# A change to a kernel

A Trainium2 kernel in raw Bass. Each change is traced through the code before it is run; then its result is given, and at the end why.

## The inputs

From the reference program:

~~~python
D_MODEL = 2048
BATCH = 1
SEQ = 256
DEPTH = 1
GRID_W = 64
N_META = 16
EPS = 1e-6
NEG_INF = -1e30
NA_HEADS = 8
NA_HEAD_DIM = 128
NA_WIN_ROWS = 8
NA_WIN_COLS = 16
NA_COL_BLOCK = 16
NA_KEY_COLS = NA_COL_BLOCK + NA_WIN_COLS
MLA_HEADS = 8
MLA_Q_RANK = 512
MLA_KV_RANK = 256
MLA_NOPE_DIM = 128
MLA_ROPE_DIM = 64
MLA_V_DIM = 128
MLA_QK_DIM = MLA_NOPE_DIM + MLA_ROPE_DIM
ROPE_THETA = 10000.0
Q_BLOCK = 128
D_FF = 5632
CONV_W = 3
NA_WIDTH = NA_HEADS * NA_HEAD_DIM
MLA_WIDTH = MLA_HEADS * MLA_V_DIM
D_MIX = NA_WIDTH + MLA_WIDTH
IN_COLS = 3 * NA_WIDTH + MLA_Q_RANK + MLA_KV_RANK + MLA_ROPE_DIM
IN_SPLITS = [NA_WIDTH, 2 * NA_WIDTH, 3 * NA_WIDTH, 3 * NA_WIDTH + MLA_Q_RANK, 3 * NA_WIDTH + MLA_Q_RANK + MLA_KV_RANK]
HEAD_DIM = 128
MOBA_HEADS = 8
MOBA_BLOCK = 256
MOBA_TOPK = 3
MOBA_Q_CHUNK = 32
SB_HEADS = 8
SB_Q_BLOCK = 128
POOL_WINDOWS = (2, 4, 8, 16)
POOL_GROUPS = len(POOL_WINDOWS)
POOL_GROUP = 256
POOL_WIDTH = POOL_GROUP * POOL_GROUPS
N_BRANCH = 3
def setup_inputs(seed=0):
    out = dict(first_inputs(seed))
    for name, value in second_inputs(seed + 1).items():
        if name != "x":
            out[name + "_2"] = value
    return out
def setup_inputs(seed=0):
    import zlib
    import numpy as np
    out = dict(_drawn_inputs(seed))
    spreads = {}
    factors = {'conv_b': 8.0,
     'norm_mix_2': 6.208,
     'norm_ffn_2': 17.829,
     'pool_scale_2': 8.0,
     'norm_final_2': 7.919,
     'rel_bias_2': 4.884}
    for name, (base, spread) in spreads.items():
        noise = np.random.default_rng([zlib.crc32(name.encode()), seed]).standard_normal(out[name].shape)
        drawn = base * np.exp(spread * noise) if base else spread * noise
        out[name] = __import__('jax').numpy.asarray(drawn.astype(out[name].dtype))
    for name, factor in factors.items():
        out[name] = (out[name] * factor).astype(out[name].dtype)
    return out
~~~

## The kernel

This version passes the check below. Parts that the changes do not touch are left out, as marked.

~~~python
from contextlib import ExitStack
import numpy as np
import concourse.bass as bass
from concourse import mybir
F32 = mybir.dt.float32
F32R = mybir.dt.float32r
ACT = mybir.ActivationFunctionType
ALU = mybir.AluOpType
AX_X = mybir.AxisListType.X
P = 128
D = 2048
DB = D // P
META = 16
SEQ = 256
L = META + SEQ
Q0 = META - 2
NQ = L - Q0
QT = 3
QR = NQ // QT
# ... lines 20 to 41 left out
SQ = 32
# ... lines 43 to 61 left out
def chunks_behind(at, j=0):
    return at.n + j if isinstance(at, At) else at.i * at.chunks + (at.first.n + j)
def groups_behind(at, per, j=0):
# ... lines 65 to 75 left out
def build(nc, hT, wts, vecs, ident, ones, tril, triu, cos_sin, na_bias, moba_bias,
          inv_count, final_row, out):
    NCH = wts.shape[0]
    with ExitStack() as ctx:
        def sb(name, shape, dt=F32):
            return ctx.enter_context(nc.sbuf_tensor(name, shape, dt))
        def sem(name):
            return ctx.enter_context(nc.semaphore(name))
# ... lines 84 to 106 left out
        def at(name, offset, shape, dt=F32):
            return nc.alloc_sbuf_tensor_at(name, shape, dt, offset=arena + offset)
# ... lines 109 to 115 left out
        knope = at("knope", 47872, [P, HEADS, L])
        vmla = at("vmla", 56576, [P, HEADS, L])
        kpe_w = at("kpe_w", 56576, [P, DB, 2 * ROPE], F32R)
        qnope = at("qnope", 65280, [P, HEADS, L])
# ... lines 120 to 122 left out
        ones_r = at("ones_r", 90496, [P, P], F32R)
        tril_r = at("tril_r", 91008, [P, P], F32R)
        sbsh = at("sbsh", 91520, [P, 3 * P], F32R)
        T0 = 73984
        sq2 = at("sq2", T0, [P, 2, L])
        sq_lo = at("sq_lo", T0, [P, 2, L], F32R)
# ... lines 129 to 136 stand in the diff
        vt = at("vt", T0 + 7616, [P, 3, P])
        sx = at("sx", T0 + 9152, [P, 3, L])
        pt = at("pt", T0 + 12416, [P, 3, NQ])
        sqr = at("sqr", T0 + 12416, [ROPE, L])
        qg = at("qg", T0 + 13504, [ROPE, L])
        osq = at("osq", T0 + 14592, [P, NQ])
        oq = at("oq", T0, [P, 4, NQ])
        mq = at("mq", T0, [P, 3, SEQ])
# ... lines 145 to 158 left out
        bias2 = at("bias2", T0 + 4352, [P, 2, SEQ])
# ... lines 160 to 181 left out
        msum = at("msum", T0, [P, 4, 2, GC])
# ... lines 183 to 185 left out
        ms = at("ms", T0 - 4 * DB * SEQ, [P, 2, DB, SEQ], F32R)
# ... lines 187 to 198 left out
        aux = ctx.enter_context(nc.psum_tensor("aux", [P, 4, 512], F32))
        cos_s, sin_s, kpe, kpe_sq = (tab[:, k, :] for k in range(4))
        kpe_g = quad_b[0:ROPE, 3, :]
        raw_landed = [sem(f"raw_landed{s}") for s in range(RING)]
        hi_ready, lo_ready = sem("hi_ready"), sem("lo_ready")
        chunk_used = sem("chunk_used")
        block_done = sem("block_done")
        bank_free = sem("bank_free")
        group_out = sem("group_out")
        vec_landed, consts_landed, eps_ready = sem("vec_landed"), sem("consts_landed"), sem("eps_ready")
        gains_landed, ones_landed = sem("gains_landed"), sem("ones_landed")
        half_hi_ready = sem("half_hi_ready")
        pair_landed = [sem(f"pair_landed{b}") for b in range(DB // 2)]
        warm_ready = sem("warm_ready")
        cq_scaled = sem("cq_scaled")
        xh_ready = sem("xh_ready")
        sq_ready, sq_used = sem("sq_ready"), sem("sq_used")
        x_ready = sem("x_ready")
        ss_ready, ss_sum, rs_ready = sem("ss_ready"), sem("ss_sum"), sem("rs_ready")
        lat_hi, lat_ready, lat_sum, lat_rs = sem("lat_hi"), sem("lat_ready"), sem("lat_sum"), sem("lat_rs")
        lat_added = sem("lat_added")
        silu_in, silu_out = sem("silu_in"), sem("silu_out")
        act_hi, act_ready, act_turned = sem("act_hi"), sem("act_ready"), sem("act_turned")
        bias_landed, bias_free = sem("bias_landed"), sem("bias_free")
        tables_landed = sem("tables_landed")
        pool_step, pool_ready = sem("pool_step"), sem("pool_ready")
        tri_ready = sem("tri_ready")
        root_sum = sem("root_sum")
        yb_hi, yb_ready = sem("yb_hi"), sem("yb_ready")
        m_sum, m_hi, m_ready = sem("m_sum"), sem("m_hi"), sem("m_ready")
        last_sum, last_turned = sem("last_sum"), sem("last_turned")
# ... lines 230 to 237 stand in the diff
                self.sx, self.pt, self.vt, self.osq, self.small, self.ss = sx, pt, vt, osq, small, ss
                self.kind, self.rows, self.tiles, self.keys, self.scale = kind, rows, tiles, keys, scale
                self.nq = rows * tiles
                windows = windows or [(0, (t + 1) * rows if kind == "moba" else keys) for t in range(tiles)]
                last = max(end for _, end in windows)
                self.kt = [(k // key_rows, k, min(key_rows, last - k)) for k in range(0, last, key_rows)]
                self.s = S[kind]
                self.starts = [a for a, _ in windows]
                self.spans = [b - a for a, b in windows]
                self.kt_of = [[(kt, k - a, min(nk, b - k)) for kt, k, nk in self.kt if a <= k < b] for a, b in windows]
                if kind == "na":
                    self.kt = [(kt, k, P) for kt, k, _ in self.kt]
                    self.kt_of = [[(kt, k, P) for kt, k, _ in tiles] for tiles in self.kt_of]
            def whole(self):
                return len(set(self.spans)) == 1
            def parts(self):
                return [(slice(0, self.tiles), self.keys)] if self.whole() else \
                    [(slice(t, t + 1), n) for t, n in enumerate(self.spans)]
        NA = Att("na", QR, QT, L, P, float(P) ** -0.5, sx_na, pt_na, vt_na, osq_na, small_na, ss_na, NA_WINDOWS)
        MLA = Att("mla", QR, QT, L, KR, 1.0, sx, pt, vt, osq, small, ss)
        MOBA = Att("moba", P, SEQ // P, SEQ, P, float(P) ** -0.5, sx, pt,
# ... lines 259 to 279 left out
        WIDE_FFN = 4
        WIDE_DOWN = WIDE_FFN + 11
        WIDE_IN2 = WIDE_DOWN + 4
        WIDE_IN2S = WIDE_IN2 + 4
        WIDE_MERGEA = WIDE_IN2S + 6
        WIDE_OUT2 = WIDE_MERGEA
        assert nc.sbuf_base <= arena
# ... lines 287 to 292 stand in the diff
        def in_columns(ap):
            return ap.rearrange("p (c r) -> p c r", r=ROWS)
        def both_ends(ap):
            return ap.rearrange("p (b m) -> p b m", m=META)[:, ::NA_KEYS // META - 1, :]
        def twice(ap):
            return ap.unsqueeze(1).to_broadcast([P, 2, META])
        def flat(ap):
            return ap.rearrange("p e n -> p (e n)")
# ... lines 301 to 306 left out
        def bank(ob, n, rows=slice(0, P), first=0):
# ... lines 308 to 327 left out
        def _(sp):
# ... lines 329 to 373 left out
        def _(pool):
# ... lines 375 to 388 left out
            pool.wait_ge(MOBA.s["done"], HEADS + 1)
            pool.dma_start(tril_s[:], tril).then_inc(tables_landed, 16)
            pool.wait_ge(group_out, WIDE_MERGEA)
            pool.wait_ge(SB["done"], HEADS)
# ... lines 393 to 417 left out
        def _(act):
            def high_part(at, j):
# ... lines 420 to 423 left out
                if is_rope_keys(at, j):
                    act.activation(kpe_w[:, :, 0:ROPE], rope_keys(slot_of(at, j)), ACT.Copy).then_inc(hi_ready, 1)
                    return
                act.activation(whi[:, slot_of(at, j), :], raw[:, slot_of(at, j), :], ACT.Copy).then_inc(hi_ready, 1)
# ... lines 428 to 430 left out
            def inv_rms(dst, src, n_features, wait, wait_n, done):
# ... lines 432 to 434 left out
                act.activation(dst, dst, ACT.Exp, scale=-0.5).then_inc(done, 1)
            def residual(at, b0, gain, cols, dst_cols, chunks, evicted, done=2):
# ... lines 437 to 439 left out
                for ob in range(4):
                    act.activation(xh[:, bass.ds(b0 + ob, 1), dst_cols], h[:, bass.ds(b0 + ob, 1), cols],
                                   ACT.Copy, scale=vec[:, bass.ds(b0 + (VEC[gain] + ob), 1)]).then_inc(xh_ready, 1)
                n = cols.stop - cols.start
                act.activation(quad_b[:, :, 0:n], h[:, bass.ds(b0, 4), cols], ACT.Square).then_inc(sq_ready, 1)
            def exponentials(a, hd):
                act.wait_ge(a.s["sx"], hd + 1)
# ... lines 447 to 452 left out
                last.then_inc(a.s["exp"], 1)
            def copy_transposed(a, hd):
                act.wait_ge(a.s["pt"], hd + 1)
                r = a.kt[0][2]
                if a is not MOBA:
                    act.activation(a.pt[0:r, 0:2, 0:a.nq], aux[0:r, 0:2, 0:a.nq], ACT.Copy).then_inc(a.s["ptc"], 1)
# ... lines 459 to 461 left out
                last.then_inc(a.s["ptc"], 1)
            def copy_values_transposed(a):
                r, r2 = a.kt[0][2], a.kt[2][2]
                if a is NA:
                    act.activation(flat(a.vt), aux[:, 3, 0:3 * P], ACT.Copy).then_inc(a.s["vt"], 1)
                    return
                act.activation(flat(a.vt[0:r, 0:2, :]), aux[0:r, 3, 0:2 * P], ACT.Copy)
                act.activation(a.vt[0:r2, 2, :], aux[0:r2, 3, 2 * P:3 * P], ACT.Copy).then_inc(a.s["vt"], 1)
            def outputs(a, hd, dst, gain):
                act.wait_ge(a.s["pv"], hd + 1)
# ... lines 472 to 478 left out
            def mla_squares(hd):
# ... lines 480 to 485 left out
                last.then_inc(MLA.s["sqn"], 1)
            def mla_value_copy(hd):
                if hd == 0:
                    act.wait_ge(bank_free, 4 + 4 * (AT_KVUP.g + 3))
                act.activation(vc[:], flat(vmla[:, bass.ds(hd, 1), :]), ACT.Copy).then_inc(MLA.s["vc"], 1)
            def mla_squares_high(hd):
                act.wait_ge(MLA.s["sqa"], hd + 1)
                act.activation(sq_hi[:], sq2[:], ACT.Copy).then_inc(MLA.s["sqh"], 1)
            def mla_rope_squares(hd):
                if hd >= ROUNDED:
                    act.activation(sqr[:], flat(qrope[:, bass.ds(hd, 1), :]), ACT.Square)
                act.activation(qg[:], flat(qrope[:, bass.ds(hd, 1), :]), ACT.Copy,
                               scale=vec[0:ROPE, VEC["q_rope_g"]:VEC["q_rope_g"] + 1]).then_inc(MLA.s["sq"], 1)
            def mla_rope_high(hd):
                act.wait_ge(MLA.s["rt"], hd + 1)
                act.activation(krs[0:ROPE], krt[:], ACT.Copy)
                for half in (slice(0, ROPE), slice(ROPE, P)):
                    last = act.activation(qrh[half], sqr[:, Q0:L], ACT.Copy)
                last.then_inc(MLA.s["rh"], 1)
            def na_squares(hd):
                act.wait_ge(bank_free, 4 + 4 * (AT_QKV.g + 3 * (hd // 4) + 2))
                act.activation(sq2_na[:], qkv[:, 0:2 * HEADS, :].rearrange("p (s e) n -> p s e n", e=HEADS)
                               [:, :, hd, :], ACT.Square).then_inc(NA.s["sq"], 1)
            def na_values(hd):
# ... lines 510 to 512 left out
                act.activation(both_ends(vc_na[:, 0:NA_KEYS]), twice(v[:, 0:META]), ACT.Copy).then_inc(NA.s["vc"], 1)
# ... lines 514 to 544 left out
            for ob in range(4):
# ... lines 546 to 549 left out
                act.activation(halves(quad_a[:, ob, Q0:L]), bank(ob, NQ), ACT.Copy).then_inc(bank_free, 1)
            high_part(AT_CKV, 0)
            inv_rms(rstd[:], aux[:, 3, 0:L], D, ss_sum, 1, rs_ready)
            def latent(at, k0, blocks, gain, c0):
                act.wait_ge(bank_free, groups_behind(at, 4, 4 + 4))
                for k in range(blocks):
                    act.activation(lath[:, k0 + k, c0:L], quad_a[:, k, c0:L], ACT.Copy,
# ... lines 557 to 561 left out
            latent(AT_CQ, 0, CQB, VEC["cq_g"], Q0).then_inc(lat_hi, 1)
            high_parts(AT_CKV, CC + 1, 3)
            inv_rms(rs_a[:, Q0:L], aux[:, 3, Q0:L], CQB * P, lat_sum, 1, lat_rs)
            high_parts(AT_QUP, 2)
            latent(AT_CKV, CQB, CKVB, VEC["ckv_g"], 0)
            act.activation(kpe_g, kpe, ACT.Copy, scale=vec[0:ROPE, VEC["k_rope_g"]:VEC["k_rope_g"] + 1])
# ... lines 568 to 573 left out
            act.activation(ones_1[:], ones_s[:], ACT.Copy)
# ... lines 575 to 580 left out
            for j in range(6 * CD):
                hd, step = j // 6, j % 6
                na = hd - 4
                if step == 0:
# ... lines 585 to 587 left out
                        outputs(MLA, hd - 1, mixbh, VEC["out_g"] + HEADS)
                    mla_rope_squares(hd)
                    if na >= 0:
                        inv_rms(sq2_na[:], aux[:, 0:2, 0:L], P, NA.s["sums"], na + 1, NA.s["rs"])
                    high_part(AT_QKV, j)
                    if na >= 0:
                        na_values(na)
# ... lines 595 to 602 stand in the diff
                    if na >= 0:
                        act.wait_ge(NA.s["vtp"], na + 1)
                        copy_values_transposed(NA)
                        mla_rope_high(hd)
                        exponentials(NA, na)
                elif step == 3:
                    high_part(AT_QKV, j)
# ... lines 610 to 624 left out
            for hd in range(4, HEADS):
# ... lines 626 to 628 left out
                inv_rms(sq2_na[:], aux[:, 0:2, 0:L], P, NA.s["sums"], hd + 1, NA.s["rs"])
# ... lines 630 to 635 left out
                if hd == 4:
                    inv_rms(rs_b[:, 0:NQ], aux[:, 3, Q0:L], HEADS * P, ss_sum, 2, rs_ready)
# ... lines 638 to 640 left out
                act.wait_ge(NA.s["vtp"], hd + 1)
# ... lines 642 to 647 left out
            act.activation(osq_na[:], aux[:, 3, Q0:L], ACT.Ln, scale=1.0 / (HEADS * P), bias=eps_s[:, 0:1])
# ... lines 649 to 651 left out
            residual(AT_OUTA, 0, "ffn_g", slice(Q0, L), slice(Q0, L), CH, 1)
            with act.Fori(1, 4) as i:
                residual(Turn(AT_OUTA, i, CH, 1), i * 4, "ffn_g", slice(Q0, L), slice(Q0, L), CH, i + 1)
            def norm_in_first_group(at, k, done=0):
                high_parts(at, CD - 1, done)
                inv_rms(rstd[:], aux[:, 3, 0:L], D, ss_sum, k, rs_ready)
                high_part(at, CD - 1)
            def roots_of(sums, count):
                act.wait_ge(sums, count)
# ... lines 661 to 671 left out
            def product_high(i):
                act.wait_ge(group_out, i + (WIDE_FFN + 1))
                act.activation(acth[:, bass.ds(i * 4, 4), :], turned[:], ACT.Copy).then_inc(act_hi, 1)
# ... lines 675 to 717 left out
            def values_by_token(at, dst):
                act.wait_ge(block_done, groups_behind(at, 3, 1))
                for t in range(2):
                    if t == 1:
                        act.wait_ge(chunk_used, chunks_behind(at, CD))
                    act.activation(dst[:, :, t * P:(t + 1) * P].rearrange("p (s e) d -> p s e d", e=2), token_values(t),
                                   ACT.Copy, scale=roots[:, t:t + 1]).then_inc(bank_free, 2)
# ... lines 725 to 729 left out
            def moba_head(at, i, by_token):
                act.activation(mq[:], qkvu[:, 0:3 * HEADS, :].rearrange("p (s e) n -> p s e n", e=HEADS)
                               [:, :, bass.ds(i, 1), :].rearrange("p s e n -> p s (e n)"), ACT.Copy)\
                    .then_inc(MOBA.s["qk"], 1)
                for j in range(CD):
# ... lines 735 to 739 left out
                    elif j == 5:
                        act.wait_ge(MOBA.s["pv"], i + 1)
                        act.activation(flat(yah[:, bass.ds(i, 1), :]), aux[:, 3, 0:SEQ], ACT.Copy).then_inc(MOBA.s["out"], 1)
# ... lines 743 to 755 left out
            act.wait_ge(MOBA.s["done"], HEADS + 1)
            act.wait_ge(tables_landed, 48)
            act.activation(ones_r[:], ones_s[:], ACT.Copy)
            act.activation(tril_r[:], tril_s[:], ACT.Copy).then_inc(tri_ready, 1)
            with act.Fori(0, 4) as i:
                at = Turn(AT_MERGEA, i, CD + CH, 2)
                for j in range(CD + CH):
# ... lines 763 to 776 left out
                    elif j in (3, CD + 2):
                        act.wait_ge(SB["u"], hd + 1)
                        act.activation(sbl[:], sbz[:], ACT.Exp).then_inc(SB["exp"], 1)
                    elif step == 5:
                        act.wait_ge(SB["pv"], hd + 1)
                        act.activation(flat(ych[:, bass.ds(hd, 1), :]), aux[:, 3, 0:SEQ], ACT.Copy).then_inc(SB["out"], 1)
# ... lines 783 to 785 left out
                    if j in (2, CD):
                        act.wait_ge(SB["sp"], hd + 1)
                        act.activation(sbsh[:], sbs[:], ACT.Copy).then_inc(SB["sh"], 1)
# ... lines 789 to 810 left out
            with act.Fori(0, 3) as i:
# ... lines 812 to 814 left out
                act.activation(mh[:, bass.ds(i * 4, 4), :], turned[:], ACT.Copy).then_inc(m_hi, 1)
# ... lines 816 to 830 left out
            def turned_high(i):
                act.wait_ge(act_turned, i + 1)
                act.activation(acth[:, bass.ds(i * 4, 4), :], turned[:], ACT.Copy).then_inc(act_hi, 1)
# ... lines 834 to 864 left out
            def scaled(t, k):
                yk = y[:, t, k * GC:(k + 1) * GC]
                return act.activation(yk, yk, ACT.Copy, scale=y_root[:, t:t + 1]).then_inc(out_act, 1)
# ... lines 868 to 885 left out
        def _(dve):
            def low_part(at, j):
                j += AHEAD
                dve.wait_ge(hi_ready, chunks_behind(at, j + 1))
                if is_rope_keys(at, j):
                    dve.tensor_tensor(kpe_w[:, :, ROPE:2 * ROPE], rope_keys(slot_of(at, j)),
                                      kpe_w[:, :, 0:ROPE].bitcast(F32), ALU.subtract).then_inc(lo_ready, 1)
                    return
                dve.tensor_tensor(wlo[:, slot_of(at, j), :], raw[:, slot_of(at, j), :],
                                  whi[:, slot_of(at, j), :].bitcast(F32), ALU.subtract).then_inc(lo_ready, 1)
# ... lines 896 to 924 left out
            def turn_over(src, dst, first, last):
                for n in range(first, last):
                    a, c = n // 4 * SQ, n % 4
                    done = dve.transpose(dst[c * SQ:(c + 1) * SQ].rearrange("p e (t n) -> p t e n", t=2)[:, :, :, a:a + SQ],
# ... lines 929 to 961 left out
            def scaled_scores(a, hd, bias=None, bias_ready=None):
                R, T, K = a.rows, a.tiles, a.keys
                dve.wait_ge(a.s["scores"], hd + 1)
                if bias is None:
                    dve.tensor_reduce(a.small[0:R, 0, 0:T], aux[0:R, 0:T, 0:K], AX_X, ALU.max, negate=True)\
                        .then_inc(a.s["sx"], 1)
                    return
                dve.wait_ge(*bias_ready)
                for t, n in a.parts():
                    last = dve.scalar_tensor_tensor(a.sx[0:R, t, 0:n], aux[0:R, t, 0:n], a.scale, bias[0:R, t, 0:n],
# ... lines 972 to 974 left out
                for t, n in a.parts():
                    last = dve.tensor_reduce(a.small[0:R, 0, t], a.sx[0:R, t, 0:n], AX_X, ALU.max, negate=True)
                last.then_inc(a.s["sx"], 1)
            def probabilities(a, hd):
                R, T, K = a.rows, a.tiles, a.keys
                dve.wait_ge(a.s["exp"], hd + 1)
                dve.reciprocal(a.small[0:R, 2, 0:T], a.small[0:R, 1, 0:T])
                dve.drain()
                for t, n in enumerate(a.spans):
                    last = dve.tensor_scalar(a.sx[0:R, t, 0:n], a.sx[0:R, t, 0:n], a.small[0:R, 2, t:t + 1], None,
                                             ALU.mult)
                last.then_inc(a.s["p"], 1)
            def copy_transposed(a, hd):
                dve.wait_ge(a.s["pt"], hd + 1)
                r, q = a.kt[2][2], 2 * QR if a is NA else 0
                dve.tensor_copy(a.pt[0:r, 2, q:a.nq], aux[0:r, 2, q:a.nq]).then_inc(a.s["ptd"], 1)
            def outputs(a, hd, hi, lo, gain):
                dve.wait_ge(a.s["out"], hd + 1)
                scale = vec[:, bass.ds(hd + gain, 1)]
                if a is NA:
                    dve.scalar_tensor_tensor(lo[:, hd, 0:2], aux[:, 3, 0:2], scale, hi[:, hd, 0:2].bitcast(F32),
                                             ALU.mult, ALU.subtract)
                    dve.scalar_tensor_tensor(by_column(lo[:, hd, 2:NQ]), in_columns(aux[:, 3, 2:NQ]), scale,
                                             by_column(hi[:, hd, 2:NQ].bitcast(F32)), ALU.mult, ALU.subtract)
                else:
                    dve.scalar_tensor_tensor(flat(lo[:, bass.ds(hd, 1), 0:NQ]), aux[:, 3, 0:NQ], scale,
                                             flat(hi[:, bass.ds(hd, 1), 0:NQ]).bitcast(F32), ALU.mult, ALU.subtract)
                dve.tensor_tensor(a.ss[:, Q0:L], a.ss[:, Q0:L], a.osq[:], ALU.add).then_inc(a.s["done"], 1)
# ... lines 1003 to 1016 left out
            def add_key_rope_squares(hd):
                dve.wait_ge(MLA.s["sqn"], hd + 1)
                dve.tensor_tensor(sq2[0:ROPE, 1, :], sq2[0:ROPE, 1, :], kpe_sq, ALU.add)
            def add_query_rope_squares(hd):
                dve.wait_ge(MLA.s["sq"], hd + 1)
                dve.tensor_tensor(sq2[0:ROPE, 0, :], sq2[0:ROPE, 0, :], sqr[:], ALU.add).then_inc(MLA.s["sqa"], 1)
            def add_rope_squares(hd):
                dve.wait_ge(MLA.s["sqn"], hd + 1)
                dve.tensor_tensor(sq2[0:ROPE, 1, :], sq2[0:ROPE, 1, :], kpe_sq, ALU.add)
                dve.tensor_tensor(sq2[ROPE:P, 0, :], sq2[ROPE:P, 0, :], rope_sq, ALU.add).then_inc(MLA.s["sqa"], 1)
            def mla_squares_low(hd):
                dve.wait_ge(MLA.s["sqh"], hd + 1)
# ... lines 1029 to 1038 stand in the diff
                dve.tensor_tensor(krt[:], kpe, sq2[0:ROPE, 1, :], ALU.mult)
                dve.drain()
                dve.tensor_tensor(sqr[:, Q0:L], sqr[:, Q0:L], sq2[0:ROPE, 0, Q0:L], ALU.mult).then_inc(MLA.s["rt"], 1)
            def mla_rope_low(hd):
                dve.wait_ge(MLA.s["rh"], hd + 1)
                dve.tensor_tensor(krs[ROPE:P], krt[:], krs[0:ROPE].bitcast(F32), ALU.subtract)
                dve.tensor_tensor(qrl[0:ROPE], sqr[:, Q0:L], qrh[0:ROPE].bitcast(F32), ALU.subtract)\
                    .then_inc(MLA.s["rl"], 1)
            def na_normed(hd):
                dve.wait_ge(NA.s["rs"], hd + 1)
                q, k, rq, rk = qkv[:, hd, :], qkv[:, HEADS + hd, :], sq2_na[:, 0, :], sq2_na[:, 1, :]
                gq, gk = (vec[:, VEC[g]:VEC[g] + 1] for g in ("na_q_g", "na_k_g"))
                dve.scalar_tensor_tensor(qn_na[:, 0:2], q[:, Q0:META], gq, rq[:, Q0:META], ALU.mult, ALU.mult)
                dve.scalar_tensor_tensor(in_columns(qn_na[:, 2:NQ]), by_column(q[:, META:L]), gq, by_column(rq[:, META:L]),
                                         ALU.mult, ALU.mult)
                dve.scalar_tensor_tensor(both_ends(kn_na[:]), twice(k[:, 0:META]), gk, twice(rk[:, 0:META]),
                                         ALU.mult, ALU.mult)
                dve.scalar_tensor_tensor(in_columns(kn_na[:, META:L]), by_column(k[:, META:L]), gk, by_column(rk[:, META:L]),
                                         ALU.mult, ALU.mult).then_inc(NA.s["qk"], 1)
            dve.memset(vc[:], 0.0).then_inc(warm_ready, 1)
            dve.memset(eps_s[:], EPS)
            dve.memset(qrl[ROPE:P].bitcast(F32), 0.0)
            for q in (qnope[:, :, 0:Q0], qrope[:, :, 0:Q0], qkv[:, 0:HEADS, 0:Q0]):
                dve.memset(q, 0.0)
            dve.drain()
            dve.sem_inc(bank_free, 4)
            dve.sem_inc(eps_ready, 1)
            for a in (MLA, NA, MOBA):
                dve.sem_inc(a.s["done"], 1)
            dve.wait_ge(gains_landed, 16)
            def fold_squares(pair):
# ... lines 1070 to 1074 left out
            for j in range(CD):
                for b in (2 * j, 2 * j + 1):
                    dve.wait_ge(xh_ready, b + 1)
                    last = dve.scalar_tensor_tensor(xl[:, b, :], h[:, b, :],
                                                    vec[:, VEC["mix_g"] + b:VEC["mix_g"] + b + 1],
                                                    xh[:, b, :].bitcast(F32), ALU.mult, ALU.subtract)
# ... lines 1081 to 1097 left out
            for ob in range(4):
                last = dve.tensor_tensor(quad_a[:, ob, Q0:L], quad_a[:, ob, Q0:L], rstd[:, Q0:L], ALU.mult)
# ... lines 1100 to 1103 left out
            for k in range(CQB):
                last = dve.scalar_tensor_tensor(latl[:, k, Q0:L], quad_a[:, k, Q0:L],
                                                vec[:, VEC["cq_g"] + k:VEC["cq_g"] + k + 1],
                                                lath[:, k, Q0:L].bitcast(F32), ALU.mult, ALU.subtract)
            last.then_inc(lat_ready, 1)
            dve.tensor_tensor(quad_b[:, 0:2, Q0:L], quad_b[:, 0:2, Q0:L], quad_b[:, 2:4, Q0:L], ALU.add)
            dve.drain()
            dve.tensor_tensor(quad_b[:, 0, Q0:L], quad_b[:, 0, Q0:L], quad_b[:, 1, Q0:L], ALU.add).then_inc(lat_added, 1)
# ... lines 1112 to 1117 left out
            for part, rows in ((kpe, slice(0, ROPE)), (kpe_sq, slice(ROPE, P))):
# ... lines 1119 to 1122 left out
            for g in range(3):
# ... lines 1124 to 1130 left out
                if g < 2:
# ... lines 1132 to 1139 left out
                    if g == 0:
                        dve.wait_ge(lat_hi, 2)
                        for k in range(CKVB):
                            last = dve.scalar_tensor_tensor(latl[:, CQB + k, :], quad_a[:, k, :],
                                                            vec[:, VEC["ckv_g"] + k:VEC["ckv_g"] + k + 1],
                                                            lath[:, CQB + k, :].bitcast(F32), ALU.mult, ALU.subtract)
                        last.then_inc(lat_ready, 1)
                    continue
                for ob in range(4):
                    wait_block(at, 2, ob)
                    for half, rows in enumerate((slice(0, ROPE), slice(ROPE, P))):
                        last = dve.tensor_tensor(halves(qrope[:, 2 * ob + half, Q0:L]), bank(ob, NQ, rows),
                                                 halves(rs_a[rows, Q0:L]), ALU.mult)
                    last.then_inc(bank_free, 1)
            for g in range(4):
# ... lines 1155 to 1157 left out
                times_rms(at, 1, lambda ob: (knope if g < 2 else vmla)[:, 4 * (g % 2) + ob, :], slice(0, L), rs_b)
# ... lines 1159 to 1163 left out
            for j in range(6 * CD):
# ... lines 1165 to 1169 left out
                def evict_group():
                    if j % CD == CD - 1:
                        half, part = divmod(j // CD, 3)
                        c0 = 0 if part else Q0
                        times_rms(AT_QKV.past(j - CD + 1, j // CD), CD,
                                  lambda ob: qkv[:, part * HEADS + 4 * half + ob, c0:L], slice(c0, L))
                if step == 0:
# ... lines 1177 to 1184 left out
                    else:
                        dve.wait_ge(MLA.s["sq"], hd + 1)
# ... lines 1187 to 1191 left out
                elif step == 1:
# ... lines 1193 to 1196 left out
                    rope_first = j % CD == CD - 1 and na < 0
                    if rope_first:
                        dve.wait_ge(MLA.s["rs"], hd + 1)
                        mla_rope_normed(hd)
                    mla_normed(hd)
                    if j % CD == CD - 1 and na >= 0:
# ... lines 1203 to 1214 stand in the diff
                            dve.memset(sx_na[0:QR, t, NA.spans[t]:2 * P], 0.0)
                    if na >= 0:
                        scaled_scores(NA, na, bias, (bias_landed, (na + 1) * 16))
                        mla_rope_low(hd)
                    behind = j % CD == 0 and na >= 0
                    low_part(AT_QKV, j - 1 if behind else j)
# ... lines 1221 to 1241 left out
            def add_to_h(hd):
                dve.drain()
                hq = h[:, 4 * (hd - 4):4 * (hd - 3), Q0:L]
# ... lines 1245 to 1305 left out
            def gated_products(following, i):
# ... lines 1307 to 1316 left out
                dve.tensor_tensor(actl[:, bass.ds(i * 4, 4), :], turned[:],
                                  acth[:, bass.ds(i * 4, 4), :].bitcast(F32), ALU.subtract).then_inc(act_ready, 1)
# ... lines 1319 to 1369 left out
            def moba_head(at, i, by_token):
                for j in range(CD):
# ... lines 1372 to 1376 left out
                    elif j == 5:
                        dve.wait_ge(MOBA.s["out"], i + 1)
                        dve.tensor_tensor(flat(yal[:, bass.ds(i, 1), :]), aux[:, 3, 0:SEQ],
                                          flat(yah[:, bass.ds(i, 1), :]).bitcast(F32), ALU.subtract)\
                            .then_inc(MOBA.s["done"], 1)
# ... lines 1382 to 1395 left out
            def masked_exponentials(hd):
                dve.wait_ge(SB["exp"], hd + 1)
# ... lines 1398 to 1401 left out
            with dve.Fori(0, 4) as i:
                start = Turn(AT_MERGEA, i, CD + CH, 2)
                for j in range(CD + CH):
# ... lines 1405 to 1421 left out
                    if j in (1, CD):
                        dve.wait_ge(SB["sh"], hd + 1)
                        dve.tensor_tensor(sbsl[:], sbs[:], sbsh[:].bitcast(F32), ALU.subtract).then_inc(SB["sl"], 1)
                    elif j in (3, CD + 2):
                        dve.wait_ge(SB["cum"], hd + 1)
                        dve.tensor_tensor(sbz[:], sbz[:], aux[:, 2, 0:SBN], ALU.subtract).then_inc(SB["u"], 1)
                    elif j == 4:
                        masked_exponentials(hd)
                    elif step == 5:
                        dve.wait_ge(SB["out"], hd + 1)
                        dve.tensor_tensor(flat(ycl[:, bass.ds(hd, 1), :]), aux[:, 3, 0:SEQ],
                                          flat(ych[:, bass.ds(hd, 1), :]).bitcast(F32), ALU.subtract).then_inc(SB["done"], 1)
# ... lines 1434 to 1457 left out
            with dve.Fori(0, 3) as i:
# ... lines 1459 to 1467 left out
                dve.tensor_tensor(ml[:, bass.ds(i * 4, 4), :], turned[:], mh[:, bass.ds(i * 4, 4), :].bitcast(F32),
                                  ALU.subtract).then_inc(m_ready, 1)
# ... lines 1470 to 1496 left out
            def turned_parts(at, i):
# ... lines 1498 to 1504 left out
                dve.tensor_tensor(actl[:, bass.ds(i * 4, 4), :], turned[:], acth[:, bass.ds(i * 4, 4), :].bitcast(F32),
                                  ALU.subtract).then_inc(act_ready, 1)
# ... lines 1507 to 1575 left out
        def _(pe):
# ... lines 1577 to 1660 left out
            def transpose_probabilities(a, hd):
# ... lines 1662 to 1666 left out
                last.then_inc(a.s["pt"], 1)
            def weigh_values(a, hd):
                pe.wait_ge(a.s["ptc"], hd + 1)
                if len(a.kt) > 2:
                    pe.wait_ge(a.s["ptd"], hd + 1)
                if a is NA:
# ... lines 1673 to 1677 left out
                    product(2, 2 * QR, NQ, False, True).then_inc(a.s["pv"], 1)
# ... lines 1679 to 1683 left out
                last.then_inc(a.s["pv"], 1)
# ... lines 1685 to 1727 left out
            for _ in range(WARM):
                pe.matmul(aux[:, 0, 0:L], vc[:, 0:P], vc[:], start=True, stop=True)
# ... lines 1730 to 1738 left out
            for kt in range(DB):
                if kt == DB // 2:
                    pe.wait_ge(lat_added, 1)
                    pe.wait_ge(rs_ready, 1)
                    pe.matmul(aux[:, 3, Q0:L], ones_s[:], quad_b[:, 0, Q0:L], start=True, stop=True).then_inc(lat_sum, 1)
# ... lines 1744 to 1758 left out
            def mla_sums(hd):
                if hd < ROUNDED:
                    pe.wait_ge(MLA.s["sql"], hd + 1)
                else:
                    pe.wait_ge(MLA.s["sqa"], hd + 1)
                pe.wait_ge(MLA.s["done"], hd + 1)
                for k in range(2):
                    if hd < ROUNDED:
                        pe.matmul(aux[:, k, 0:L], ones_1[:], sq_hi[:, k, :], start=True, stop=False)
                        pe.matmul(aux[:, k, 0:L], ones_1[:], sq_lo[:, k, :], start=False, stop=True)
                    else:
                        pe.matmul(aux[:, k, 0:L], ones_s[:], sq2[:, k, :], start=True, stop=True)
                pe.wait_ge(MLA.s["vc"], hd + 1)
# ... lines 1772 to 1779 stand in the diff
                    last = pe.matmul(aux[0:QR, t, 0:L], qrl[:, t * QR:(t + 1) * QR], krs[:], start=False, stop=True)
                last.then_inc(MLA.s["scores"], 1)
            def na_sums(hd):
                pe.wait_ge(NA.s["sq"], hd + 1)
                for s in range(2):
                    last = pe.matmul(aux[:, s, 0:L], ones_s[:], sq2_na[:, s, :], start=True, stop=True)
                last.then_inc(NA.s["sums"], 1)
            def na_scores(hd):
                pe.wait_ge(NA.s["qk"], hd + 1)
                for t in range(QT):
                    a, n = NA.starts[t], NA.spans[t]
                    last = pe.matmul(aux[0:QR, t, 0:n], qn_na[:, t * QR:(t + 1) * QR], kn_na[:, a:a + n], start=True, stop=True)
                last.then_inc(NA.s["scores"], 1)
            def na_values(hd):
                pe.wait_ge(NA.s["vc"], hd + 1)
                pe.wait_ge(NA.s["done"], hd + 1)
                transpose_values(vc_na, NA.kt).then_inc(NA.s["vtp"], 1)
            for j in range(6 * CD):
# ... lines 1798 to 1803 left out
                if step == 0:
                    if na >= 0:
                        pe.wait_ge(NA.s["rs"], na + 1)
                    mla_sums(hd)
                elif step == 1 and na >= 0:
                    pe.wait_ge(MLA.s["rs"], hd + 1)
                    na_scores(na)
                    pe.wait_ge(MLA.s["vt"], hd + 1)
                    na_values(na)
                elif step == 2:
                    if na >= 0:
                        pe.wait_ge(NA.s["sx"], na + 1)
                    mla_scores(hd)
                elif step == 3 and na >= 0:
                    pe.wait_ge(MLA.s["exp"], hd + 1)
# ... lines 1819 to 1823 left out
                elif step == 5:
                    if na >= 0:
                        pe.wait_ge(NA.s["done"], na + 2)
                    if hd == HEADS - 1:
                        pe.wait_ge(MLA.s["ptc"], hd + 1)
                        pe.wait_ge(MLA.s["ptd"], hd + 1)
# ... lines 1830 to 1833 left out
            for hd in range(4, HEADS):
# ... lines 1835 to 1839 left out
                for j in range(CH):
                    chunk(at, j, CH, xq(mixbh), xq(mixbl), NQ, halfway=finish_head if j == 3 else None)
                    if j == 0:
                        na_scores(hd)
                        pe.wait_ge(MLA.s["done"], HEADS + 1)
# ... lines 1845 to 1850 left out
            for j in range(CH):
                pe.wait_ge(NA.s["done"], 2 * j + 3)
# ... lines 1853 to 1885 left out
            def moba_head(at, i, by_token):
                for j in range(CD):
# ... lines 1888 to 1891 left out
                    if j == 0:
                        pe.wait_ge(MOBA.s["qk"], i + 1)
                        pe.wait_ge(MOBA.s["done"], i + 1)
                        for t, n in enumerate(MOBA.spans):
                            last = pe.matmul(aux[:, t, 0:n], mq[:, 0, t * P:(t + 1) * P], mq[:, 1, 0:n], start=True, stop=True)
                        last.then_inc(MOBA.s["scores"], 1)
# ... lines 1898 to 1905 left out
            pe.wait_ge(MOBA.s["done"], HEADS + 1)
            pe.wait_ge(bank_free, 4 * AT_MERGEA.g + 1)
            with pe.Fori(0, 4) as i:
                start = Turn(AT_MERGEA, i, CD + CH, 2)
                for j in range(CD + CH):
# ... lines 1911 to 1931 left out
                    elif step == 5:
                        pe.wait_ge(SB["a"], hd + 1)
                        pe.matmul(aux[:, 3, 0:SEQ], sbkv[:, 1, 0:P], sbl[:, 0:SEQ], start=True, stop=False)
                        pe.matmul(aux[:, 3, P:SEQ], sbkv[:, 1, P:SEQ], sbl[:, SEQ:SBN], start=False, stop=True)\
                            .then_inc(SB["pv"], 1)
# ... lines 1937 to 2153 left out
~~~

## The check

Each version is built for the chip and then run in the instruction-level simulator with its race detector on. The run must end, and the outputs must be finite and agree with the reference within bounds. A version can fail by a data race, a semaphore race, a deadlock, NaN or inf, wrong values, a read of memory that it has not written, or a refusal by the build. The simulator fills memory that was never written with NaN and refuses most reads of bytes that still belong to an earlier tile.

## Change 1, to the kernel above

~~~diff
--- before.py
+++ after.py
@@ -129,8 +129,10 @@
         sq_hi = at("sq_hi", T0 + 9152, [P, 2, L], F32R)
         ones_1 = at("ones_1", T0 + 15648, [P, P], F32R)
         rope_sq = at("rope_sq", 90496, [P, L])[ROPE:P]
-        qn = at("qn", T0 + 2176, [P, L])
-        kn = at("kn", T0 + 3264, [P, L])
+        qk = at("qk", T0 + 2176, [P, NQ + L])
+        qn, kn = qk[:, 0:NQ], qk[:, NQ:NQ + L]
+        qk_lo = at("qk_lo", T0 + 2176, [P, NQ + L], F32R)
+        qk_hi = at("qk_hi", 34816, [P, NQ + L], F32R)
         qrh = at("qrh", T0 + 4352, [P, NQ], F32R)
         qrl = at("qrl", T0 + 5440, [P, NQ], F32R)
         vc = at("vc", T0 + 6528, [P, L])
@@ -230,8 +232,9 @@
         row_landed, y_squared, y_times_g = sem("row_landed"), sem("y_squared"), sem("y_times_g")
         half_done, half_added, half_squared = sem("half_done"), sem("half_added"), sem("half_squared")
         root_out, out_act, out_dve, stored = sem("root_out"), sem("out_act"), sem("out_dve"), sem("stored")
-        STEPS = ("sqn", "sq", "sqa", "sqh", "sql", "vc", "sums", "rs", "qk", "rt", "rh", "rl", "vtp", "vt", "scores", "sx", "exp", "p", "pt", "ptc", "ptd", "pv", "out", "done")
-        S = {k: {s: sem(f"{k}_{s}") for s in STEPS} for k in ("na", "mla", "moba")}
+        STEPS = ("sqn", "sq", "sqa", "sqh", "sql", "qkh", "qkl", "vc", "sums", "rs", "qk", "rt", "rh", "rl", "vtp", "vt", "scores", "sx", "exp", "p", "pt", "ptc", "ptd", "pv", "out", "done")
+        MLA_STEPS = ("sqn", "sqa", "sqh", "sql", "qkh", "qkl", "rt", "rh", "rl")
+        S = {k: {s: sem(f"{k}_{s}") for s in STEPS if k == "mla" or s not in MLA_STEPS} for k in ("na", "mla", "moba")}
         SB = {s: sem(f"sb_{s}") for s in ("copy", "z", "zs", "ln", "sp", "sh", "sl", "cum", "u", "exp", "a", "pv", "out", "done")}
         class Att:
             def __init__(self, kind, rows, tiles, keys, key_rows, scale, sx, pt, vt, osq, small, ss, windows=None):
@@ -287,6 +290,7 @@
         assert AT_END.n + RING == NCH
         NCONST = 2 * 16
         ROUNDED = 4
+        ROUNDED_SCORES = (0, 2, 3)
         MOBA_TURNS = ((0, 4, False), (4, 6, True), (6, HEADS, False))
         def by_column(ap):
             return ap.rearrange("p (r c) -> p c r", r=ROWS)
@@ -595,8 +599,12 @@
                 elif step == 1:
                     inv_rms(sq2[:], aux[:, 0:2, 0:L], MLA_QK, MLA.s["sums"], hd + 1, MLA.s["rs"])
                     copy_values_transposed(MLA)
+                    if hd in ROUNDED_SCORES:
+                        act.wait_ge(MLA.s["qk"], hd + 1)
+                        act.activation(qk_hi[:], qk[:], ACT.Copy).then_inc(MLA.s["qkh"], 1)
+                        mla_rope_high(hd)
                     high_part(AT_QKV, j)
-                    if na < 0:
+                    if na < 0 and hd not in ROUNDED_SCORES:
                         mla_rope_high(hd)
                 elif step == 2:
                     high_part(AT_QKV, j)
@@ -1029,10 +1037,10 @@
                 dve.tensor_tensor(sq_lo[:], sq2[:], sq_hi[:].bitcast(F32), ALU.subtract).then_inc(MLA.s["sql"], 1)
             def mla_normed(hd):
                 dve.wait_ge(MLA.s["rs"], hd + 1)
-                dve.scalar_tensor_tensor(qn[:, 0:NQ], flat(qnope[:, bass.ds(hd, 1), Q0:L]),
+                dve.scalar_tensor_tensor(qn, flat(qnope[:, bass.ds(hd, 1), Q0:L]),
                                          vec[:, VEC["q_nope_g"]:VEC["q_nope_g"] + 1], sq2[:, 0, Q0:L],
                                          ALU.mult, ALU.mult)
-                dve.scalar_tensor_tensor(kn[:], flat(knope[:, bass.ds(hd, 1), :]),
+                dve.scalar_tensor_tensor(kn, flat(knope[:, bass.ds(hd, 1), :]),
                                          vec[:, VEC["k_nope_g"]:VEC["k_nope_g"] + 1], sq2[:, 1, :],
                                          ALU.mult, ALU.mult).then_inc(MLA.s["qk"], 1)
             def mla_rope_normed(hd):
@@ -1203,12 +1211,13 @@
                         evict_group()
                     if not rope_first:
                         mla_rope_normed(hd)
-                    if rope_first:
+                    if hd in ROUNDED_SCORES:
+                        dve.wait_ge(MLA.s["qkh"], ROUNDED_SCORES.index(hd) + 1)
+                        dve.tensor_tensor(qk_lo[:], qk[:], qk_hi[:].bitcast(F32), ALU.subtract).then_inc(MLA.s["qkl"], 1)
+                    if na < 0:
                         mla_rope_low(hd)
                     if na < 0 or j % CD < CD - 1:
                         low_part(AT_QKV, j)
-                    if na < 0 and not rope_first:
-                        mla_rope_low(hd)
                 elif step == 2:
                     if na == 0:
                         for t in range(1, QT):
@@ -1772,8 +1781,16 @@
                 transpose_values(vc, MLA.kt).then_inc(MLA.s["sums"], 1)
             def mla_scores(hd):
                 pe.wait_ge(MLA.s["qk"], hd + 1)
-                for t in range(QT):
-                    pe.matmul(aux[0:QR, t, 0:L], qn[:, t * QR:(t + 1) * QR], kn[:], start=True, stop=False)
+                if hd in ROUNDED_SCORES:
+                    pe.wait_ge(MLA.s["qkl"], ROUNDED_SCORES.index(hd) + 1)
+                    for t in range(QT):
+                        q = slice(t * QR, (t + 1) * QR)
+                        pe.matmul(aux[0:QR, t, 0:L], qk_hi[:, q], qk_hi[:, NQ:NQ + L], start=True, stop=False)
+                        pe.matmul(aux[0:QR, t, 0:L], qk_hi[:, q], qk_lo[:, NQ:NQ + L], start=False, stop=False)
+                        pe.matmul(aux[0:QR, t, 0:L], qk_lo[:, q], qk_hi[:, NQ:NQ + L], start=False, stop=False)
+                else:
+                    for t in range(QT):
+                        pe.matmul(aux[0:QR, t, 0:L], qn[:, t * QR:(t + 1) * QR], kn, start=True, stop=False)
                 pe.wait_ge(MLA.s["rl"], hd + 1)
                 for t in range(QT):
                     pe.matmul(aux[0:QR, t, 0:L], qrh[:, t * QR:(t + 1) * QR], krs[:], start=False, stop=False)
~~~

### Trace

1. The hunks, in order.
- Hunk 1: `qn`, `kn` become views of one tensor `qk` [P, NQ+L] at T0+2176; new `qk_lo` (F32R, same offset) and `qk_hi` (F32R, offset 34816).
- Hunk 2: steps `qkh`, `qkl` added; NA and MOBA lose the semaphores in `MLA_STEPS`.
- Hunk 3: `ROUNDED_SCORES = (0, 2, 3)`.
- Hunk 4: ScalarE step 1 waits on `qk`, writes `qk_hi`, increments `qkh`, and runs `mla_rope_high` before `high_part` for those heads.
- Hunk 5: `mla_normed` writes the views.
- Hunk 6: VectorE step 1 waits on `qkh`, writes `qk_lo`, increments `qkl`; `mla_rope_low` moves before `low_part` for every `na < 0`.
- Hunk 7: `mla_scores` waits on `qkl` and runs three F32R matmuls per tile into `aux` banks 0 to 2.

2. Sizes. L = 272, Q0 = 14, NQ = 258, QR = 86. `qk` has 530 columns, 2120 bytes, from T0+2176 to T0+4296, below `qrh` at T0+4352 and above `sq2`, which ends at T0+2176. `kn` now starts at byte 1032 of `qk`, a multiple of 4. `qk_hi` spans 34816 to 36936, below `knope` at 47872. The tensors placed under 47872 are declared in lines that are left out, so the other occupant of those bytes is not visible.

3. Semaphores. Before: 3 × 24 = 72. After: 26 + 2 × 17 = 60, so the count falls. Does NA or MOBA look up a removed key? The printed uses of `sqn`, `sqa`, `sqh`, `sql`, `rt`, `rh`, `rl` all go through `MLA.s`. The shared helpers use `sx`, `exp`, `p`, `pt`, `ptc`, `ptd`, `pv`, `out`, `done`, `scores`, `vt`, and NA adds `sq`, `sums`, `rs`, `qk`, `vc`, `vtp`; all of these stay.

4. Loop indices. `hd, step = j // 6, j % 6` and the test `hd == HEADS - 1` give 6·CD = 48, CD = 8. Step 1 falls at j = 1, 7, 13, 19, 25, 31, 37, 43. `rope_first` needs j % 8 == 7 and na < 0: only j = 7, hd = 1. So heads 0, 2, 3 are exactly the na < 0 heads without `rope_first`. `qkh` and `qkl` take the values 1, 2, 3 at heads 0, 2, 3, and `ROUNDED_SCORES.index(hd) + 1` gives 1, 2, 3. Each wait has one producer engine and one matching increment per head.

5. Counts of `rt`, `rh`, `rl`. ScalarE calls `mla_rope_high` in the new branch for heads 0, 2, 3, under `na < 0 and hd not in ROUNDED_SCORES` for head 1, and in step 2 for heads 4 to 7: once per head. VectorE calls `mla_rope_low` under `na < 0` for heads 0 to 3 and in step 2 for heads 4 to 7. The only wait in the removed call is the one on `rh`, which the new call carries as well.

6. Can step 1 wait in a cycle at head 0 (j = 1)? ScalarE: `inv_rms` raises `rs` to 1, values copy, wait `qk` ≥ 1, `qkh` → 1, wait `rt` ≥ 1, `rh` → 1, then `high_part`. VectorE: `mla_normed` waits `rs` ≥ 1, `qk` → 1, `mla_rope_normed` gives `rt` → 1, wait `qkh` ≥ 1, `qkl` → 1, wait `rh` ≥ 1, `rl` → 1, then `low_part` waits on `hi_ready`. The chain runs rs, qk, qkh, rt, rh, hi_ready, and nothing VectorE does before `rt` needs the delayed `high_part`; `evict_group` acts only when j % CD == CD - 1, so not at j = 1. VectorE's step 0 `low_part` needs only the `high_part` of ScalarE's step 0. Heads 2 and 3 (j = 13, 19; j % 8 = 5, 3) repeat this with values 3 and 4 on `qk`, `rt`, `rh`. Head 1 keeps its order: `high_part` then `mla_rope_high` on ScalarE, `mla_rope_low` then `low_part` on VectorE. No cycle forms among the printed waits.

7. TensorE. `mla_scores` in step 2 waits on `qk`, `qkl`, `rl`, all raised in VectorE's step 1, for heads 0, 2 and 3 without a TensorE action later than `mla_sums`. For heads 0, 2 and 3 the `lo_ready` increment of step 1 comes later than before, after `rl`. The chunk calls in lines 1798 to 1803 are left out.

8. Who writes before each new read? `qk`: both `scalar_tensor_tensor` ops cover columns 0:258 and 258:530, so all 530. The increment sits on the second; the Trainium skill, in "PSUM — Partial Sum Buffer", states that the VectorE queue is strict FIFO and that an increment attached to an engine instruction fires on its completion. ScalarE reads after `qk` ≥ hd+1. `qk_hi` is fully written before `qkh`. The subtraction reads `qk`, written earlier on VectorE; the chain qk → ScalarE → `qkh` → wait orders that same-engine read by semaphore. TensorE reads `qk_hi` and `qk_lo` after `qkl`.

9. Is the in-place write sound? `qk_lo[:]` and `qk[:]` cover identical bytes with identical patterns, so each element is read and written at the same position. The Trainium skill, in "VectorE: DVE Perf Modes", limits the two-port split to single-source ops; `tensor_tensor` streams in one order. Both inputs start at partition 0, one quadrant. ScalarE's read of `qk` is complete at `qkh`. After the write the bytes hold `qk_lo`, and the rounded branch reads only `qk_lo` and `qk_hi`. Head 1 reads `qn`, `kn`, freshly rewritten by its own `mla_normed`.

10. Overwrite across heads. `mla_normed(1)` overwrites `qk_lo`, read by the head 0 matmuls. It waits on `rs` ≥ 2, which follows `sums` ≥ 2, raised by TensorE after those matmuls; the Trainium skill, in "TensorE: Matmul & The Clock Gate", states that matmuls start and end in program order. `qk_hi` at head 3 is written after `inv_rms` (`sums` ≥ 4) and `qk` ≥ 4, so after the head 2 matmuls and after VectorE's head 2 subtraction. Both overwrites are ordered.

11. Neighbours of the moved ops. `mla_rope_high` writes `krs`, `qrh` after `rt` ≥ hd+1, which follows `rs` and so the previous head's score matmuls. `mla_rope_low` reads `krt`, `sqr` through rt → rh. Neither touches PSUM, so no bank conflict is added.

12. PSUM and values. Each tile t has its own bank, 86 partitions × 272 columns, under 512. `start=True` is only on the first matmul per bank, and the rope matmuls then accumulate and stop. Both operands are F32R SBUF tensors, written under an F32R name by ScalarE or VectorE; moving offsets 258 and widths 272, 86 are whole elements. The sum is hi·hi + hi·lo + lo·hi; the dropped lo·lo term is second order in the rounding error, small against the scores.

13. Forecast. No fault is certain on the printed lines: counts match, no cycle forms, every new read has a writer. The open risk is a live tensor at 34816 to 36936, whose declaration is not printed; a clash there would show as a race or a stale read. Among the printed accesses the riskiest is the in-place `qk_lo` write over `qk`, closed by `dve.wait_ge(MLA.s["qkh"], ROUNDED_SCORES.index(hd) + 1)`. The version is expected to pass.

Verdict before the run: it passes the check (chance of passing: 72 in 100).

### Result

The version passed the check. It also gave the right result on a Trainium2 chip.

## Why change 1 passed

A near version read memory that it had not written, or went out of bounds:

~~~text
RuntimeError: Attempt to read data for sbuf tensor qk_70 (id: 43) accessed memory that's potentially conflicting with
  - qk_lo_71 (line 108, 
~~~

From that version to this one (the hunks that bear on the fault; one other is left out):

~~~diff
--- before.py
+++ after.py
@@ -130,8 +130,8 @@
         ones_1 = at("ones_1", T0 + 15648, [P, P], F32R)
         rope_sq = at("rope_sq", 90496, [P, L])[ROPE:P]
-        qk = at("qk", T0 + 2176, [P, 2, L])
-        qn, kn = qk[:, 0, :], qk[:, 1, :]
-        qk_lo = at("qk_lo", T0 + 2176, [P, 2, L], F32R)
-        qk_hi = at("qk_hi", 34816, [P, 2, L], F32R)
+        qk = at("qk", T0 + 2176, [P, NQ + L])
+        qn, kn = qk[:, 0:NQ], qk[:, NQ:NQ + L]
+        qk_lo = at("qk_lo", T0 + 2176, [P, NQ + L], F32R)
+        qk_hi = at("qk_hi", 34816, [P, NQ + L], F32R)
         qrh = at("qrh", T0 + 4352, [P, NQ], F32R)
         qrl = at("qrl", T0 + 5440, [P, NQ], F32R)
@@ -1038,8 +1038,8 @@
             def mla_normed(hd):
                 dve.wait_ge(MLA.s["rs"], hd + 1)
-                dve.scalar_tensor_tensor(qn[:, 0:NQ], flat(qnope[:, bass.ds(hd, 1), Q0:L]),
+                dve.scalar_tensor_tensor(qn, flat(qnope[:, bass.ds(hd, 1), Q0:L]),
                                          vec[:, VEC["q_nope_g"]:VEC["q_nope_g"] + 1], sq2[:, 0, Q0:L],
                                          ALU.mult, ALU.mult)
-                dve.scalar_tensor_tensor(kn[:], flat(knope[:, bass.ds(hd, 1), :]),
+                dve.scalar_tensor_tensor(kn, flat(knope[:, bass.ds(hd, 1), :]),
                                          vec[:, VEC["k_nope_g"]:VEC["k_nope_g"] + 1], sq2[:, 1, :],
                                          ALU.mult, ALU.mult).then_inc(MLA.s["qk"], 1)
@@ -1066,5 +1066,4 @@
             dve.memset(vc[:], 0.0).then_inc(warm_ready, 1)
             dve.memset(eps_s[:], EPS)
-            dve.memset(qn[:, NQ:L], 0.0)
             dve.memset(qrl[ROPE:P].bitcast(F32), 0.0)
             for q in (qnope[:, :, 0:Q0], qrope[:, :, 0:Q0], qkv[:, 0:HEADS, 0:Q0]):
~~~

The weakest place is the pair `qk` and `qk_lo`: two names on the same bytes at `T0 + 2176`. The rule comes from the check and the message: most reads are refused while the bytes still belong to another tensor. `dve.tensor_tensor(qk_lo[:], qk[:], ...)` hands every byte to `qk_lo`, so every column of `qk[:]` must be rewritten under `qk` before the next whole read.

The line `qk = at("qk", T0 + 2176, [P, NQ + L])` ensures this. It has 258 + 272 = 530 columns, and `mla_normed` writes 0:258 through `qn` and 258:530 through `kn` on every head.

The near version used `[P, 2, L]`, 544 columns. It wrote `qn[:, 0:NQ]` and `kn[:]`, leaving 14 columns, `qn[:, NQ:L]`, filled only once by `dve.memset(qn[:, NQ:L], 0.0)`. Head 0's subtraction gave them to `qk_lo`, and no later write returned them. The message names `qk_70` against `qk_lo_71` but not the instruction; it is likely `act.activation(qk_hi[:], qk[:], ACT.Copy)` at head 2, since head 1 reads only rewritten columns. The printed q slices end at 3 × 86 = 258, short of those 14 columns, so harm on a chip is unlikely; the near version's own matmul lines and a chip run of it are not shown.

The trace in hindsight. The forecast was right. Step 8 decided it: the two ops "cover columns 0:258 and 258:530, so all 530", the property the near version lacked; step 9 added the rewrite on the next head. Step 7 places the raise of `rl` in VectorE's step 1, which holds for heads 0 to 3 only; for heads 4 to 7 `mla_rope_low` runs in step 2, as step 5 says. Step 2 could not see the other occupant of 34816 to 36936, and step 7 rested on left-out chunk calls; the pass settles both for this run, and the chip run was also right. Step 4 inferred CD = 8 without a printed value. Step 13 ranked the `qkh` wait as the guard of the riskiest access, whereas the near version broke on column coverage.

To carry over. Where a tensor is overwritten in place under a second name inside a loop, check that every column of the next whole-tensor read is rewritten under the first name on each trip; a one-time memset of padding does not survive the first trip.
